# A change to a kernel

A Trainium2 kernel in Tile. Each change is traced through the code before it is run; then its result is given, and at the end why.

## The inputs

From the reference program:

~~~python
D_MODEL = 1024
BATCH = 1
SEQ = 1024
DEPTH = 1
DEC_BATCH = 8
DEC_SEQ = 1
PAST_LEN = 1024
PAGE_SIZE = 128
NSA_HEADS = 8
NSA_KV_HEADS = 2
NSA_GROUP = NSA_HEADS // NSA_KV_HEADS
HEAD_DIM = 64
NSA_WIDTH = NSA_HEADS * HEAD_DIM
KV_WIDTH = NSA_KV_HEADS * HEAD_DIM
CMP_BLOCK = 32
CMP_STRIDE = 16
CMP_RATIO = CMP_BLOCK // CMP_STRIDE
CMP_HIDDEN = 128
SEL_BLOCK = 64
SEL_RATIO = SEL_BLOCK // CMP_STRIDE
N_SEL = 16
WINDOW = 512
Q_BLOCK = 128
HG_HEADS = 4
HG_DIM = 128
HG_WIDTH = HG_HEADS * HG_DIM
HG_CHUNK = 64
MIX_WIDTH = NSA_WIDTH + HG_WIDTH
PLE_DIM = 256
EPS = 1e-6
NEG = -1e30
FORCE_BONUS = 1e6
IN_SPLITS = (('q_a', NSA_WIDTH), ('k_cmp', KV_WIDTH), ('v_cmp', KV_WIDTH), ('k_slc', KV_WIDTH), ('v_slc', KV_WIDTH),
             ('k_win', KV_WIDTH), ('v_win', KV_WIDTH), ('gate_a', 3 * NSA_HEADS), ('z_a', NSA_WIDTH),
             ('q_b', HG_WIDTH), ('f_b', HG_WIDTH), ('i_b', HG_WIDTH), ('z_b', HG_WIDTH))
_drawn_inputs = setup_inputs
def setup_inputs(seed: int = 0) -> dict:
    key = jax.random.key(seed)
    ks = jax.random.split(key, 24)
    f32 = jnp.float32
    n_pages = PAST_LEN // PAGE_SIZE
    n_used = DEC_BATCH * n_pages
    n_pool = n_used + max(1, n_used // 4)
    win_len = min(WINDOW, PAST_LEN)
    def nrm(k, shape, scale=1.0):
        return jax.random.normal(k, shape, f32) * scale
    page_table = jax.random.permutation(ks[0], n_pool)[:n_used].reshape(DEC_BATCH, n_pages).astype(jnp.int32)
    kv_tail = (2, NSA_KV_HEADS, HEAD_DIM)
    return {
        'x_prompt': nrm(ks[1], (BATCH, SEQ, D_MODEL)),
        'x_sample': nrm(ks[2], (DEC_BATCH, DEC_SEQ, D_MODEL)),
        'cache_cmp_kv': nrm(ks[3], (DEPTH, n_pool, PAGE_SIZE) + kv_tail),
        'cache_slc_kv': nrm(ks[4], (DEPTH, n_pool, PAGE_SIZE) + kv_tail),
        'cache_win_kv': nrm(ks[5], (DEPTH, DEC_BATCH, win_len) + kv_tail),
        'state_hgrn': nrm(ks[6], (DEPTH, DEC_BATCH, HG_HEADS, HG_DIM, HG_DIM), 0.3),
        'page_table': page_table,
        'p_prompt': nrm(ks[7], (DEPTH, BATCH, SEQ, PLE_DIM)),
        'p_sample': nrm(ks[8], (DEPTH, DEC_BATCH, DEC_SEQ, PLE_DIM)),
        'w_in': nrm(ks[9], (DEPTH, D_MODEL, IN_WIDTH), D_MODEL ** -0.5),
        'g_pre': 1.0 + nrm(ks[10], (DEPTH, D_MODEL), 0.1),
        'cmp_pe': nrm(ks[11], (DEPTH, 2, CMP_BLOCK, HEAD_DIM), 0.5),
        'cmp_w1': nrm(ks[12], (DEPTH, 2, CMP_BLOCK * HEAD_DIM, CMP_HIDDEN), (CMP_BLOCK * HEAD_DIM) ** -0.5),
        'cmp_b1': nrm(ks[13], (DEPTH, 2, CMP_HIDDEN), 0.01),
        'cmp_w2': nrm(ks[14], (DEPTH, 2, CMP_HIDDEN, HEAD_DIM), CMP_HIDDEN ** -0.5),
        'hg_lower': nrm(ks[15], (DEPTH + 1, HG_WIDTH), 0.5),
        'hg_norm': 1.0 + nrm(ks[16], (DEPTH, HG_DIM), 0.1),
        'w_out': nrm(ks[17], (DEPTH, MIX_WIDTH, D_MODEL), MIX_WIDTH ** -0.5),
        'g_post': 1.0 + nrm(ks[18], (DEPTH, D_MODEL), 0.1),
        'ple_proj': nrm(ks[19], (DEPTH, PLE_DIM, D_MODEL), PLE_DIM ** -0.5),
        'ple_gate': nrm(ks[20], (DEPTH, D_MODEL, D_MODEL), D_MODEL ** -0.5),
    }
def setup_inputs(seed=0):
    import zlib
    import numpy as np
    out = dict(_drawn_inputs(seed))
    spreads = {}
    factors = {'cmp_b1': 27.074}
    for name, (base, spread) in spreads.items():
        noise = np.random.default_rng([zlib.crc32(name.encode()), seed]).standard_normal(out[name].shape)
        drawn = base * np.exp(spread * noise) if base else spread * noise
        out[name] = __import__('jax').numpy.asarray(drawn.astype(out[name].dtype))
    for name, factor in factors.items():
        out[name] = (out[name] * factor).astype(out[name].dtype)
    return out
~~~

## The kernel

This version passes the check below. Parts that the changes do not touch are left out, as marked.

~~~python
from contextlib import ExitStack
import concourse.bass as bass
import concourse.tile as tile
from concourse import mybir
from concourse.masks import make_identity
F32 = mybir.dt.float32
F32R = mybir.dt.float32r
BF = mybir.dt.bfloat16
I32 = mybir.dt.int32
U8 = mybir.dt.uint8
AF = mybir.ActivationFunctionType
OP = mybir.AluOpType
# ... lines 13 to 24 left out
T = 1024
NB = 8
# ... lines 27 to 30 left out
class Kernel:
# ... lines 32 to 34 left out
    def pool(self, ctx, name, bufs=1, space=None, side=None):
# ... lines 36 to 40 left out
        return ctx.enter_context(self.tc.tile_pool(name=name, bufs=bufs, **kw))
    def mm(self, out, lhsT, rhs, start, stop):
        return self.nc.tensor.matmul(out, lhsT, rhs, start=start, stop=stop, skip_group_check=True)
# ... lines 44 to 47 left out
    def split(self, hi, lo, src, hi_eng, lo_eng):
        (hi_eng.copy if hi_eng is self.nc.scalar else hi_eng.tensor_copy)(hi, src)
        lo_eng.tensor_tensor(lo, src, hi.bitcast(F32), op=OP.subtract)
# ... lines 51 to 55 left out
    def packed(self, pool, tag, p, xp, w, nk, bufs=2):
        nc = self.nc
        width = p.shape[1]
        for k in range(nk):
            hi, lo = w(k)
# ... lines 61 to 88 left out
    def consts(self):
# ... lines 90 to 97 left out
        self.ident_r = cp.tile([128, 128], F32R, name="ident")
        self.ident = self.ident_r.bitcast(F32)
        self.kcS = cp.tile([128, NB + 1, 64], F32, name="kcS")
        ident = self.kcS[:, :2].rearrange("p a b -> p (a b)")
# ... lines 102 to 105 left out
        nc.vector.tensor_scalar(self.ones_r, self.ident, 0.0, 1.0, op0=OP.mult, op1=OP.add)
# ... lines 107 to 109 left out
        self.vcS = cp.tile([64, NB + 1, 128], F32, name="vcS")
# ... lines 111 to 122 left out
    def consts2(self, ctx, mp):
# ... lines 124 to 127 left out
        lo = tp.tile([128, 2, 4], F32, name="hg_lo")
# ... lines 129 to 162 left out
        wk = self.pool(ctx, "xwork", bufs=2)
# ... lines 164 to 202 left out
    def load_w(self, src, *parts):
# ... lines 204 to 206 left out
        for k in range(8):
# ... lines 208 to 212 left out
            hi = self.wpool.tile([128, 512], F32R, name="w_hi", bufs=9)[:, :width]
            lo = self.wpool.tile([128, 512], F32R, name="w_lo", bufs=9)[:, :width]
# ... lines 215 to 256 left out
    def project(self, ctx):
# ... lines 258 to 353 left out
        def ev_qa(f, ts, p):
            tu = zp.tile([128, 688], F32R, name="z_s", bufs=2)
            t, u = tu[:, :344], tu[:, 344:]
            self.split(t, u, p, nc.scalar, nc.vector)
# ... lines 358 to 379 left out
        self.units = [(qb, g, n % 2) for n, qb in enumerate(self.order) for g in range(2)]
# ... lines 381 to 384 left out
    def hgrn_sample(self):
# ... lines 386 to 390 left out
        for h in range(4):
            yield
            po = self.ps_t.tile([128, 512], F32, name="pt")[:32, :128]
# ... lines 394 to 396 left out
            S = hp.tile([128, NB, 128], F32, name="S0", tag="S")
# ... lines 398 to 400 left out
            bc = lambda t: t[:, h, :, None].to_broadcast([128, NB, 128])
            nc.vector.tensor_tensor(vb, vb, bc(k), op=OP.mult)
            nc.gpsimd.tensor_tensor(S, S, bc(f), op=OP.mult)
            nc.vector.tensor_tensor(S, S, vb, op=OP.add)
            nc.sync.dma_start(a["hgrn_state_sample"][0, :, h].rearrange("b k v -> k b v"), S)
            for b in range(NB):
                self.mm(po, qp[:, b], S[:, b], b == 0, b == NB - 1)
            if h:
                nc.vector.tensor_tensor(o, o, po, op=OP.add)
            else:
                nc.vector.tensor_copy(o, po)
# ... lines 412 to 414 left out
        nc.vector.tensor_scalar(ss, ss, 1.0 / 128, EPS, op0=OP.mult, op1=OP.add)
# ... lines 416 to 419 left out
        nc.tensor.transpose(pt, o, self.ident[:32, :32])
        oT = hp.tile([128, 32], F32, name="soT", bufs=1)
        nc.scalar.copy(oT, pt)
        nc.scalar.dma_start(self.oT_d[:, :, T:].rearrange("h v b -> v h b"), oT.rearrange("p (h b) -> p h b", b=NB))
    def hgrn_a(self, h, Q, K, F):
# ... lines 425 to 428 left out
        hi = hp.tile([128, T], F32R, name="QKh", tag="S")
        lo = hp.tile([128, T], F32R, name="QKl", tag="S")
        nc.gpsimd.tensor_tensor(QK, Q[:, :T], K[:, :T], op=OP.mult)
        self.split(hi, lo, QK, nc.scalar, nc.vector)
# ... lines 433 to 436 left out
        def summed(p, g):
            self.mm(p, self.ones_r, hi[:, g * 512:(g + 1) * 512], True, False)
            self.mm(p, self.ones_r, lo[:, g * 512:(g + 1) * 512], False, True)
            return p
        def diagonal(g):
            p = summed(self.ps_t.tile([128, 512], F32, name="pt"), g)
            nc.vector.copy_predicated(AT[:, 4 * g:4 * g + 4], self.lmask[0][:, None, :].to_broadcast([128, 4, 128]),
# ... lines 444 to 448 left out
        self.split(phi, plo, PR, nc.scalar, nc.vector)
        def quads():
# ... lines 451 to 454 left out
            for i in range(2):
                nc.vector.tensor_tensor(pr[:, i], q4[:, :, 2:], k4[:, :, i:i + 1].to_broadcast([128, T // 4, 2]), op=OP.mult)
            self.split(qh, ql, pr.rearrange("p s b t -> p (s b t)"), nc.scalar, nc.vector)
            for i in range(2):
# ... lines 459 to 462 left out
                nc.vector.copy_predicated(AT.rearrange("p a (b q) -> p a b q", q=4)[:, :, :, 2:],
                                          mk.to_broadcast([128, 8, 32, 2]), p.rearrange("p (a b t) -> p a b t", a=8, t=2))
        def pairs():
# ... lines 466 to 468 left out
            nc.vector.copy_predicated(AT[:, :, 1::2], self.lmask[1][:, None, 1::2].to_broadcast([128, 8, 64]),
# ... lines 470 to 472 left out
        for m in (1, 2, 4, 8, 16, 32, 64):
            for g in range(2):
# ... lines 475 to 481 left out
                elif m <= 8:
                    p = (self.ps_h if m < 8 else self.ps_b).tile([128, 512], F32, name="ph" if m < 8 else "pb").rearrange("p (a b) -> p a b", a=4)
                    for c in range(4):
                        cs = slice((4 * g + c) * 128, (4 * g + c + 1) * 128)
                        self.mm(p[:, c], K[:, cs], Q[:, cs], True, True)
                    if m < 8:
                        nc.vector.copy_predicated(AT[:, 4 * g:4 * g + 4],
                                                  self.lmask[m][:, None, :].to_broadcast([128, 4, 128]), p)
                    else:
                        pb[g] = p
                else:
# ... lines 493 to 498 left out
                    if m == 64:
                        nc.vector.copy_predicated(AT[:, 4 * g:4 * g + 4],
                                                  self.lmask[8][:, None, :].to_broadcast([128, 4, 128]), p)
            nb = n // 2
            Ev = E.rearrange("p (b two) -> p b two", two=2)
            Qv = Q[:, :T].rearrange("p (b two m) -> p b two m", two=2, m=m)
            Kv = K[:, :T].rearrange("p (b two m) -> p b two m", two=2, m=m)
            nc.vector.tensor_tensor(Qv[:, :, 1], Qv[:, :, 1], Ev[:, :, 0:1].to_broadcast([128, nb, m]), op=OP.mult)
            nc.gpsimd.tensor_tensor(Kv[:, :, 0], Kv[:, :, 0], Ev[:, :, 1:2].to_broadcast([128, nb, m]), op=OP.mult)
# ... lines 508 to 511 left out
    def hgrn_b(self, h, Q, K, E, AT):
        nc, hp, a, V = self.nc, self.hp, self.a, self.V
        vs = slice(h * 128, (h + 1) * 128)
        S = hp.tile([128, 8, 128], F32, name="S")
        for g in range(2):
            pk = self.ps_h.tile([128, 512], F32, name="ph").rearrange("p (a b) -> p a b", a=4)
            for c in range(4):
                nc.tensor.transpose(pk[:, c], K[:, (4 * g + c) * 128:(4 * g + c + 1) * 128], self.ident)
            kt = hp.tile([128, 4, 128], F32, name="kt", bufs=1)
            nc.scalar.copy(kt, pk)
# ... lines 522 to 524 left out
            for c in range(4):
# ... lines 526 to 528 left out
                else:
                    nc.vector.scalar_tensor_tensor(S[:, i], S[:, i - 1], E[:, i:i + 1], pu[:, c], op0=OP.mult, op1=OP.add)
# ... lines 531 to 533 left out
        for g in range(2):
            po = self.ps_h.tile([128, 512], F32, name="ph").rearrange("p (a b) -> p a b", a=4)
            first = None
            for c in range(4):
                i = 4 * g + c
                m = self.mm(po[:, c], AT[:, i], V[:, i, vs], c == 0, i == 0)
                if c:
                    self.after(m, first)
                else:
                    first = m
                if i:
                    self.after(self.mm(po[:, c], Q[:, i * 128:(i + 1) * 128], S[:, i - 1], False, True), first)
            nc.scalar.copy(O[:, 4 * g:4 * g + 4], po)
# ... lines 547 to 550 left out
        nc.vector.tensor_scalar(ss, ss, 1.0 / 128, EPS, op0=OP.mult, op1=OP.add)
        r = hp.tile([128, 8], F32, name="o_rs")
        self.rsqrt(hp, r, ss)
        nc.gpsimd.tensor_tensor(O, O, r[:, :, None].to_broadcast([128, 8, 128]), op=OP.mult)
        for g in range(2):
            pt = self.ps_t.tile([128, 512], F32, name="pt").rearrange("p (a b) -> p a b", a=4)
            for c in range(4):
                nc.tensor.transpose(pt[:, c], O[:, 4 * g + c], self.ident)
            ot = hp.tile([128, 512], F32, name="ot", bufs=1)
            nc.scalar.copy(ot, pt.rearrange("p c t -> p (c t)"))
# ... lines 561 to 583 left out
    def page_index(self, pool):
# ... lines 585 to 595 left out
        nc.vector.scalar_tensor_tensor(self.pidx, raw, 16.0, lane, op0=OP.mult, op1=OP.add)
# ... lines 597 to 601 left out
    def compress_setup(self, ctx):
# ... lines 603 to 605 left out
        for kv in range(2):
            hi = cp.tile([128, 16, 128], F32R, name=f"w1h{kv}", bufs=1)
            lo = cp.tile([128, 16, 128], F32R, name=f"w1l{kv}", bufs=1)
            for q in range(4):
                raw = cp.tile([128, 512], F32, name="w1r", bufs=2).rearrange("p (a b) -> p a b", a=4)
                nc.sync.dma_start(raw, a["cmp_w1"][0, kv, q * 512:(q + 1) * 512].rearrange("(c r) e -> r c e", r=128))
                self.split(hi[:, 4 * q:4 * q + 4], lo[:, 4 * q:4 * q + 4], raw, nc.scalar, nc.gpsimd)
            self.w1.append((hi, lo))
# ... lines 614 to 617 left out
        nc.scalar.dma_start(pe_t, a["cmp_pe"][0].rearrange("a (c two) d -> (a c) (two d)", two=2))
        pt = self.ps_t.tile([128, 512], F32, name="pt").rearrange("p (a b) -> p a b", a=4)
        nc.tensor.transpose(pt[:, 0, :32], pe_t, self.ident[:32, :32])
        self.pe = [cp.tile([128, 32], F32R, name=f"pe{i}", bufs=1) for i in range(2)]
        self.split(*self.pe, pt[:, 0, :32], nc.scalar, nc.vector)
        b1 = self.b1 = cp.tile([128, 2], F32, name="b1", bufs=1)
        nc.scalar.dma_start(b1, a["cmp_b1"][0].rearrange("a e -> e a"))
    def compress(self):
        nc, a = self.nc, self.a
        cp = self.zp
        X = [[cp.tile([128, 774], F32R, name=f"x{i}{j}", bufs=1) for j in range(2)] for i in range(2)]
        for x in X[0] + X[1]:
            nc.scalar.copy(x[:, 768:], self.ident[:, :6])
        src, acc = {}, {}
        def load(b0):
            for b in range(b0, b0 + 3):
# ... lines 634 to 639 left out
                for kv in range(2):
                    t = src[b, kv] = cp.tile([128, 2, 8, 64], F32, name=f"cr{kv}", tag="cr", bufs=5)
                    (nc.scalar.copy if kv else nc.vector.tensor_copy)(t, rv[:, 2 * kv:2 * kv + 2])
        def turn(b0, kv, jp):
            for g in range(2):
                pt = self.ps_h.tile([128, 512], F32, name="ph")[:, :384]
                for i in range(3):
                    j = 3 * g + i
                    nc.tensor.transpose(pt[:, i * 128:(i + 1) * 128],
                                        src[b0 + j // 2, kv][:, j % 2, 2 * jp:2 * jp + 2].rearrange("p j d -> p (j d)"),
                                        self.ident)
                gs = slice(g * 384, (g + 1) * 384)
                xh, xl = X[jp % 2]
                self.split(xh[:, gs], xl[:, gs], pt, nc.scalar, nc.vector)
# ... lines 654 to 656 left out
        def multiply(b0, kv, jp):
            n = 384 if b0 else 386
            if jp == 0:
                acc[0] = self.ps_b.tile([128, 512], F32, name="pb")[:, :n]
            hi1, lo1 = self.w1[kv]
            for off in range(4):
                c = 4 * off + jp
                f, l = jp == 0 and off == 0, jp == 3 and off == 3
                vh, vl = (x[:, off:off + 2 * n - 1:2] for x in X[jp % 2])
                self.mm(acc[0], hi1[:, c], vh, f, False)
                self.mm(acc[0], hi1[:, c], vl, False, False)
                self.mm(acc[0], lo1[:, c], vh, False, l)
            if jp == 3:
                if b0 == 0:
                    b1 = self.b1[:, kv:kv + 1]
                    nc.vector.tensor_tensor(b1, b1, acc[0][:, 384:385], op=OP.add)
                self.second(acc[0][:, :384].rearrange("p (i n) -> p i n", n=64)[:, :, :63], b0, kv)
# ... lines 674 to 682 left out
    def second(self, acc, b0, kv):
        nc, cp = self.nc, self.zp
        e = cp.tile([128, 512], F32, name="w1r", bufs=2)[:, :378].rearrange("p (i n) -> p i n", n=63)
        nc.scalar.activation(e, acc, AF.Sigmoid, bias=self.b1[:, kv:kv + 1])
        nc.vector.scalar_tensor_tensor(e, acc, self.b1[:, kv:kv + 1], e, op0=OP.add, op1=OP.mult)
        po = self.ps_t.tile([128, 512], F32, name="pt")
        if kv == 0:
            for g in range(2):
                self.mm(po[g * 64:(g + 1) * 64, :189].rearrange("p (i n) -> p i n", n=63), self.w2[:, 0], e[:, g::2], True, True)
            nc.vector.tensor_copy(self.kcS[:, b0:b0 + 3, :63], po[:, :189].rearrange("p (i n) -> p i n", n=63))
        else:
            for i in range(6):
                self.mm(po[:63, i * 64:(i + 1) * 64], e[:, i], self.w2[:, 1], True, True)
            nc.vector.tensor_copy(self.vcS[:63, b0:b0 + 3], po[:63, :384].rearrange("p (b c) -> p b c", b=3))
    def prompt_setup(self, ctx):
        nc, a, ap = self.nc, self.a, self.kvpool
        sp = self.pool(ctx, "kstage")
        self.KA, self.KB = {}, {}
        stage = lambda: sp.tile([128, 4, 128], F32, name="st", bufs=4)
        pcol = ap.tile([128, 1], F32, name="pcol")
        nc.gpsimd.iota(pcol, pattern=[[0, 1]], base=0, channel_multiplier=1, allow_small_or_imprecise_dtypes=True)
        cols = {}
        for r in range(64, 68):
            cols[r] = ap.tile([128, 1], F32, name=f"col{r}")
            nc.vector.tensor_scalar(cols[r], pcol, float(r), None, op0=OP.is_equal)
        cend = ap.tile([128, 64], F32, name="cend")
        nc.gpsimd.iota(cend, pattern=[[16, 64]], base=31, channel_multiplier=0, allow_small_or_imprecise_dtypes=True)
        aux = slice(64, 128)
        for br in range(3):
# ... lines 712 to 715 left out
        for half in range(2):
            hs = slice(half * 512, half * 512 + 512)
            pos = stage().rearrange("p a b -> p (a b)")
            nc.gpsimd.iota(pos, pattern=[[1, 512]], base=half * 512, channel_multiplier=0, allow_small_or_imprecise_dtypes=True)
            for br in range(2):
                for g in range(2):
                    nc.vector.tensor_scalar(self.KB[br, g][aux, hs], pos[aux], cols[64][aux], cols[65 + br][aux],
# ... lines 723 to 736 stand in the diff
                rows = self.kv_d[1 + br][hs].rearrange("(i p) c -> p i c", p=128)
                k = stage()
                nc.sync.dma_start(k, rows[:, :, :128])
                pt = self.ps_h.tile([128, 512], F32, name="ph")
                for i in range(4):
                    nc.tensor.transpose(pt[:, i * 128:(i + 1) * 128], k[:, i], self.ident)
                for g in range(2):
                    A, B = self.KA[br, g], self.KB[br, g]
                    src = pt[g * 64:g * 64 + 64]
                    nc.scalar.copy(B[0:64, hs], src)
                    nc.scalar.copy(A[64:128, hs], src)
                    nc.vector.tensor_tensor(A[0:64, hs], src, (A[64:128, hs] if g else B[0:64, hs]).bitcast(F32), op=OP.subtract)
                v = stage()
                nc.sync.dma_start(v, rows[:, :, 128:])
                sl = (slice(None), br, slice(4 * half, 4 * half + 4), slice(None), slice(0, 64))
                self.split(self.Vh[sl], self.Vl[sl], v.rearrange("p i (h d) -> p i h d", h=2), nc.scalar, nc.gpsimd)
# ... lines 753 to 757 left out
        nc.gpsimd.affine_select(mkw[:, :128], mkw[:, :128], pattern=[[1, 128]], compare_op=OP.is_ge, fill=-1e30, base=0,
                                channel_multiplier=-1)
        mkc = self.mkc = ap.tile([128, 120], F32, name="mkc")
        nc.gpsimd.memset(mkc, 0.0)
        nc.gpsimd.affine_select(mkc, mkc, pattern=[[-16, 120]], compare_op=OP.is_ge, fill=-1e30, base=16 * 56 - 31,
                                channel_multiplier=1)
        for g in range(2):
# ... lines 765 to 776 stand in the diff
            for i in range(2):
                Mp = self.Mp[g, i] = ap.tile([128, 4, 4], F32R, name=f"Mp{g}{i}")
                for hh in range(4):
                    nc.vector.tensor_scalar(Mp[:, hh, 0:1], pcol, 0.0, 8 * SLOPE[4 * g + hh], op0=OP.mult, op1=OP.add)
                if i == 0:
                    nc.gpsimd.memset(qx, 0.0)
                    for hh in range(4):
# ... lines 784 to 786 left out
                for hh in range(4):
                    nc.vector.tensor_scalar(QB[64:128, hh], self.ident[64:128], 0.0, 8 * SLOPE[4 * g + hh], op0=OP.mult, op1=OP.add)
    def ranges(self, qb):
        return [(0, qb), (max(0, qb - 4), qb)]
    def maxima(self, qb, g, i):
        nc, wk = self.nc, self.mw
        KB, Mp, QB = self.KB, self.Mp[g, i], self.QB[g, i]
        st = {}
        def queries():
            st["mx"] = wk.tile([128, 4, 5], F32, name="mx", bufs=3)
            qs = slice(qb * 128, qb * 128 + 128)
            QA = self.QA[g, i] = wk.tile([128, 4, 128], F32R, name="QA", bufs=3)
            for dst, src in ((QB[0:64], self.qh_d), (QA[0:64], self.qh_d), (QA[64:128], self.ql_d)):
                rows = src.rearrange("c p t -> (c p) t")[256 * g:256 * g + 256, qs]
# ... lines 801 to 803 left out
        def compressed():
# ... lines 805 to 809 left out
            nc.vector.tensor_tensor(mc, pm, self.mkc[:, None, 56 - 8 * qb:120 - 8 * qb].to_broadcast([128, 4, 64]), op=OP.add)
# ... lines 811 to 814 left out
        for br in range(2):
            k0, k1 = self.ranges(qb)[br][0] * 128, (qb + 1) * 128
            cut = [k0, k1] if k1 - k0 <= 512 else [k0, k0 + 512, k1]
            for hh in range(4):
                for c in range(len(cut) - 1):
                    def part(br=br, cut=cut, hh=hh, c=c):
                        mx = st["mx"]
                        w = cut[c + 1] - cut[c]
                        last = c == len(cut) - 2
# ... lines 824 to 826 left out
                        if last or br == 1:
                            mk = self.mks[:, 512 - w:] if last else self.mkw[:, :w]
                            junk = wk.tile([128, 512], BF, name="junk", bufs=1)[:, :w]
                            nc.vector.tensor_tensor_reduce(junk, pm, mk, 1.0, -1e30, op0=OP.add, op1=OP.max, accum_out=o)
# ... lines 831 to 833 left out
            def joined(br=br, two=len(cut) == 3):
                mx, dst = st["mx"], Mp[:, :, 1 + br]
                if two:
                    nc.vector.tensor_tensor(dst, mx[:, :, 2 * br], mx[:, :, 2 * br + 1], op=OP.max)
                nc.vector.tensor_scalar(dst, dst if two else mx[:, :, 2 * br], -1.0, None, op0=OP.mult)
            yield joined
        def aux():
# ... lines 841 to 843 left out
            nc.scalar.copy(QB[64:68], pt[:4].rearrange("p (h q) -> p h q", q=128))
        yield aux
    def branches(self, qb, g, i):
        nc, wk = self.nc, self.ap
        KA, KB, QA, QB = self.KA, self.KB, self.QA[g, i], self.QB[g, i]
        og = wk.tile([128, 4, 64], F32, name="og", bufs=3)
        for br in (2, 0, 1):
            k0, k1 = (0, 0) if br == 2 else self.ranges(qb)[br]
# ... lines 852 to 858 stand in the diff
                    self.mm(ps, KB[br, g][:, ks], QB, False, True)
                    P = wk.tile([128, 4, 128], F32, name="P", bufs=4)[:n]
                    nc.scalar.activation(P, ps, AF.Exp, scale=0.125)
                    keep = dict(compare_op=OP.is_ge, fill=0.0)
                    if br == 2:
                        nc.gpsimd.affine_select(P, P, pattern=[[0, 4], [1, 128]], base=qb * 128 - 31, channel_multiplier=-16, **keep)
                    elif kb == qb:
# ... lines 866 to 879 stand in the diff
                nc.scalar.copy(oT, acc)
                pt = self.ps_a.tile([128, 512], F32, name="pa").rearrange("p (h d) -> p h d", h=4)
                for hh in range(4):
                    nc.tensor.transpose(pt[:, hh, :65], oT[:, hh * 128:(hh + 1) * 128], self.ident[:65, :65])
                r = wk.tile([128, 4], F32, name="rden", bufs=2)
                nc.vector.tensor_scalar(r, pt[:, :, 64], 1e-30, None, op0=OP.max)
                nc.vector.reciprocal(r, r)
                gi = 12 * g + (0 if br == 2 else 1 + br)
                nc.vector.tensor_tensor(r, r, self.G[:, qb, gi:12 * g + 12:3], op=OP.mult)
                rb = r[:, :, None].to_broadcast([128, 4, 64])
                if br == 2:
                    nc.vector.tensor_tensor(og, pt[:, :, :64], rb, op=OP.mult)
                else:
                    t = wk.tile([128, 4, 64], F32, name="onrm", bufs=2)
                    nc.vector.tensor_tensor(t, pt[:, :, :64], rb, op=OP.mult)
                    nc.gpsimd.tensor_tensor(og, og, t, op=OP.add)
            yield output
        def store():
            nc.sync.dma_start(self.oa_d[qb * 128:qb * 128 + 128, g * 256:(g + 1) * 256], og.rearrange("p h d -> p (h d)"))
        yield store
    def sample_attention(self, ctx):
        nc, a = self.nc, self.a
        sp = self.pool(ctx, "samp", bufs=1, side="right")
        R = 64
        tpt = lambda: self.ps_t.tile([128, 512], F32, name="pt")
        Qb = sp.tile([128, NB, 8], F32, name="Qb")
        nc.gpsimd.memset(Qb, 0.0)
        Qv = Qb.rearrange("p b (g c two) -> p g two c b", g=2, two=2)
        Qs = sp.tile([128, 4, NB], F32, name="Qs")
        Ql = sp.tile([128, 4, NB], F32, name="Ql")
        nc.sync.dma_start(Qs, self.qh_d[:, :, T:].rearrange("c p b -> p c b"))
        nc.sync.dma_start(Ql, self.ql_d[:, :, T:].rearrange("c p b -> p c b"))
        nc.vector.tensor_tensor(Qs, Qs, Ql, op=OP.add)
# ... lines 913 to 915 left out
        Qp = sp.tile([128, NB, R], F32, name="Qp")
# ... lines 917 to 919 left out
        Qr = sp.tile([128, NB, 2 * R], F32R, name="Qr")
        self.split(Qr[:, :, :R], Qr[:, :, R:], Qp, nc.scalar, nc.vector)
        kvs = sp.tile([128, 512], F32, name="KT", bufs=4)[:NB]
        nc.sync.dma_start(kvs, self.kvs_d[:, 256:])
        pt = tpt()
        for i in range(4):
            nc.tensor.transpose(pt[:, i * NB:(i + 1) * NB], kvs[:, 128 * i:128 * i + 128], self.ident[:NB, :NB])
        nT = sp.tile([128, 4, NB], F32, name="nT")
        nc.vector.tensor_copy(nT, pt[:, :4 * NB].rearrange("p (i b) -> p i b", b=NB))
        pn = tpt()
        for br in range(2):
            pr = sp.tile([128, NB, 8], F32, name="pr", bufs=2)
            nc.vector.tensor_tensor(pr, Qb, nT[:, 2 * br, :, None].to_broadcast([128, NB, 8]), op=OP.mult)
            self.mm(pn[:R, br:br + 1], pr.rearrange("p b h -> p (b h)"), self.ones[:, :1], True, True)
        sn = sp.tile([R, 2], F32, name="sn")
# ... lines 935 to 937 left out
        gate = sp.tile([R, 3], F32, name="gate")
        nc.sync.dma_start(gate, gd.rearrange("b (h t) -> (b h) t", t=3))
        li = sp.tile([R, R], I32, name="li")
        lj = sp.tile([R, R], I32, name="lj")
        nc.gpsimd.iota(li, pattern=[[0, R]], base=0, channel_multiplier=1)
        nc.gpsimd.iota(lj, pattern=[[1, R]], base=0, channel_multiplier=0)
        sl = sp.tile([R, 1], I32, name="sl")
        nc.vector.tensor_scalar(sl, li[:, :1], 7, None, op0=OP.bitwise_and)
        nc.vector.tensor_scalar(sl, sl, -1.0, 126.0, op0=OP.mult, op1=OP.add)
# ... lines 947 to 950 left out
        GM = sp.tile([R, R], F32, name="GM")
        nc.vector.tensor_tensor(GM, li, lj, op=OP.is_equal)
        def softmax(s, sn_c, g_c, mx=None):
            m = sp.tile([R, 4], F32, name="sm", bufs=2)
# ... lines 955 to 960 left out
            if sn_c is not None:
                nc.scalar.activation(m[:, 2:3], sn_c, AF.Exp, bias=m[:, 0:1])
                nc.vector.tensor_tensor(m[:, 1:2], m[:, 1:2], m[:, 2:3], op=OP.add)
# ... lines 964 to 972 left out
        pc = tpt()
        for b in range(NB):
            self.mm(pc[:R, :63], Qp[:, b], self.kcS[:, b, :63], b == 0, b == NB - 1)
        sc = sp.tile([R, 68], F32, name="sc")
# ... lines 977 to 979 left out
        nc.vector.tensor_tensor(sc[:, :63], pc[:R, :63], sc[:, :63], op=OP.add)
        softmax(sc[:, :63], None, None)
        pi = tpt()
        self.mm(pi[:R, :63], GM, sc[:, :63], True, True)
        imp = sp.tile([R, 64], F32, name="imp")
        nc.vector.tensor_copy(imp[:, :63], pi[:R, :63])
        ps = sp.tile([R, 14], F32, name="psel")
        iv = [imp[:, 4 + k:min(63, 4 + k + 56):4] for k in range(5)]
        nc.vector.scalar_tensor_tensor(ps, iv[1], 2.0, iv[0], op0=OP.mult, op1=OP.add)
        for k in (2, 3):
            nc.vector.scalar_tensor_tensor(ps, iv[k], 2.0, ps, op0=OP.mult, op1=OP.add)
        nc.vector.tensor_tensor(ps, ps, iv[4], op=OP.add)
        ex = sp.tile([R, 2], F32, name="exb")
        bi = sp.tile([R, 16], F32, name="bi")
        nc.gpsimd.iota(bi, pattern=[[1, 16]], base=0, channel_multiplier=0, allow_small_or_imprecise_dtypes=True)
        nc.vector.tensor_reduce(ex[:, 0:1], ps, axis=AX.X, op=OP.min)
        nc.vector.scalar_tensor_tensor(ps, ps, ex[:, 0:1], bi[:, 1:15], op0=OP.is_equal, op1=OP.mult)
        nc.vector.tensor_reduce(ex[:, 1:2], ps, axis=AX.X, op=OP.max)
        nc.vector.tensor_scalar(bi, bi, ex[:, 1:2], -1e30, op0=OP.is_equal, op1=OP.mult)
        nc.vector.tensor_scalar(sc[:, :63], sc[:, :63], gate[:, 0:1], None, op0=OP.mult)
        pT = tpt()
        nc.tensor.transpose(pT[:63, :R], sc[:, :63], self.ident[:R, :R])
        PTc = sp.tile([64, R], F32, name="PTc")
        nc.vector.tensor_copy(PTc[:63], pT[:63, :R])
        PT, new = [], []
        VS = sp.tile([128, NB, 8, 128], F32, name="VS")
        def window(b0, kv):
            t = sp.tile([128, 8, 256], F32, name="sg", bufs=3).rearrange("p j (x c) -> p (j x) c", x=2)
            t = t.rearrange("p (b j) c -> p b j c", b=4)
            for b in range(b0, b0 + 4):
                nc.sync.dma_start(t[:, b - b0], a["cache_win_kv"][0, b, :, kv].rearrange("(p j) h d -> p j (h d)", j=4))
            return t
        K1 = sp.tile([128, NB, 512], F32, name="K1")
        def turned(rows):
            pt = self.ps_a.tile([128, 512], F32, name="pa")
            for j in range(4):
                nc.tensor.transpose(pt[:, j * 128:(j + 1) * 128], rows(j), self.ident)
            return pt
        def parts(src):
            hi, lo = (sp.tile([128, 512], F32R, name=f"KT{x}", tag="KT", bufs=4) for x in range(2))
            self.split(hi, lo, src, nc.scalar, nc.vector)
            return hi, lo
        for br in range(2):
            nj = 4 if br else 8
            s = sp.tile([R, nj, 128], F32, name=f"s{br}")
            nc.gpsimd.iota(s, pattern=[[1, nj], [nj, 128]], base=-128 * nj, channel_multiplier=0,
                           allow_small_or_imprecise_dtypes=True)
            nc.vector.tensor_scalar(s, s, slope, None, op0=OP.mult)
            if br == 0:
                sv = s.rearrange("p j (n r) -> p j n r", r=8)
                nc.vector.tensor_tensor(sv, sv, bi[:, None, :, None].to_broadcast([R, 8, 16, 8]), op=OP.add)
            mx = sp.tile([R, 2], F32, name="mx", bufs=2)
            for q in range(nj // 4):
                pr = tpt()
                for b in range(NB):
                    yield
                    if br == 1:
                        if b % 4 == 0:
                            wk = window(b, 0)
                        hi, lo = parts(turned(lambda j: wk[:, b % 4, j]))
                    elif q == 0:
                        kb = sp.tile([128, 8, 256], F32, name="sg", bufs=3)
                        self.gather(kb, a["cache_slc_kv"], b)
                        nc.sync.dma_start(VS[:, b], kb[:, :, 128:])
                        hi, lo = parts(turned(lambda j: kb[:, j, :128]))
                        nc.scalar.copy(K1[:, b], turned(lambda j: kb[:, 4 + j, :128]))
                    else:
                        hi, lo = parts(K1[:, b])
                    self.mm(pr, Qr[:, b], hi, b == 0, False)
                    self.mm(pr[:R], Qr[:, b, :R], lo, False, b == NB - 1)
                t = sp.tile([128, 512], F32, name="KT", bufs=4)[:R]
                nc.scalar.copy(t, pr[R:])
                sq = s[:, 4 * q:4 * q + 4].rearrange("p j k -> p (j k)")
                nc.gpsimd.tensor_tensor(sq, sq, t, op=OP.add)
                nc.vector.tensor_tensor_reduce(sq, pr[:R], sq, 1.0, -1e30, op0=OP.add, op1=OP.max, accum_out=mx[:, q:q + 1])
            if nj == 8:
                nc.vector.tensor_tensor(mx[:, 0:1], mx[:, 0:1], mx[:, 1:2], op=OP.max)
            m = softmax(s.rearrange("p j k -> p (j k)"), sn[:, br:br + 1], gate[:, 1 + br:2 + br], mx[:, 0:1])
            new.append(m)
            pT = tpt()
            for j in range(nj):
                nc.tensor.transpose(pT[:, j * R:(j + 1) * R], s[:, j], self.ident[:R, :R])
            p = sp.tile([128, nj, R], F32, name=f"PT{br}")
            nc.scalar.copy(p, pT[:, :nj * R].rearrange("p (j r) -> p j r", r=R))
            PT.append(p)
        WV = [window(b0, 1) for b0 in (0, 4)]
        o8 = sp.tile([128, NB, 512], F32, name="K1")[:8, :, :128]
        for b in range(NB):
            yield
            wv = WV[b // 4][:, b % 4]
            po = tpt()[:8, :128]
            bs = slice(b * 8, b * 8 + 8)
            self.mm(po, PTc[:63, bs], self.vcS[:63, b], True, False)
            for j in range(4):
                self.mm(po, PT[1][:, j, bs], wv[:, j], False, False)
            for j in range(8):
                self.mm(po, PT[0][:, j, bs], VS[:, b, j], False, j == 7)
            nc.vector.tensor_copy(o8[:, b], po)
        po = tpt()
        for b in range(NB):
            nc.tensor.transpose(po[:, b * 8:(b + 1) * 8], o8[:, b], self.ident[:8, :8])
        o = sp.tile([128, NB, 8], F32, name="o_s")
        nc.vector.tensor_copy(o, po[:, :R].rearrange("p (b h) -> p b h", h=8))
        for br in range(2):
            dg = sp.tile([R, R], F32, name="dg", bufs=2)
            nc.vector.tensor_scalar(dg, self.ident[:R, :R], new[br][:, 2:3], None, op0=OP.mult)
            pb = tpt()
            self.mm(pb[:, :R], self.ones[:R], dg, True, True)
            t = sp.tile([128, NB, 8], F32, name="pr", bufs=2)
            nc.vector.tensor_tensor(t, pb[:, :R].rearrange("p (b h) -> p b h", h=8),
                                    nT[:, 2 * br + 1, :, None].to_broadcast([128, NB, 8]), op=OP.mult)
            nc.vector.tensor_tensor(o, o, t, op=OP.add)
        ov = o.rearrange("p b (g c two) -> p g two c b", g=2, two=2)
# ... lines 1093 to 1102 left out
    def load_fw(self, src, half, ks, tag, bufs, pool=None):
        nc = self.nc
        out = {}
        for k in ks:
            raw = self.fw.tile([128, 512], F32, name="fw_raw", bufs=2)
            nc.sync.dma_start(raw, src[k * 128:(k + 1) * 128, half * 512:(half + 1) * 512])
            hi = (pool or self.fw).tile([128, 512], F32R, name=f"{tag}_hi", bufs=bufs)
            lo = (pool or self.fw).tile([128, 512], F32R, name=f"{tag}_lo", bufs=bufs)
            self.split(hi, lo, raw, nc.scalar, nc.vector)
            out[half, k] = (hi, lo)
        return out
    def finish(self, ctx):
        nc, a = self.nc, self.a
        wk = self.pool(ctx, "fwork", bufs=2)
        def product(p, xh, xl, w, half, nk):
            if p.shape[0] < 128:
                return self.packed(wk, "f_sg" if nk == 8 else "f_pk", p, xh, lambda k: w[half, k], nk, 2 if nk == 8 else 1)
            for k in range(nk):
                hi, lo = w[half, k]
                self.mm(p, xh[:, k], hi, k == 0, False)
                self.mm(p, xh[:, k], lo, False, False)
                self.mm(p, xl[:, k], hi, False, k == nk - 1)
            return p
        gp = wk.tile([128, D], F32, name="gpost", bufs=1)
        nc.scalar.dma_start(gp, a["g_post"].to_broadcast([128, D]))
        wg, wl, H = {}, {}, {}
        def tile(m, i):
            n = 128 if i < 8 else NB
            ts = slice(i * 128, i * 128 + n)
# ... lines 1132 to 1143 left out
            if i < 8:
# ... lines 1145 to 1147 left out
                for c in range(4):
                    nc.tensor.transpose(pt[:, c], oa[:, c * 128:(c + 1) * 128], self.ident)
# ... lines 1150 to 1153 left out
            for q, t in enumerate((zt, zb)):
                self.split(yh[:, 4 * q:4 * q + 4], yl[:, 4 * q:4 * q + 4], t, nc.scalar, nc.vector)
# ... lines 1156 to 1162 left out
            for half in range(2):
# ... lines 1164 to 1169 left out
                pms.append(pm)
            s1 = wk.tile([128, 1], F32, name="f_s1")[:n]
            nc.vector.tensor_tensor(s1, ss[:, 0:1], ss[:, 1:2], op=OP.add)
            nc.vector.tensor_scalar(s1, s1, 1.0 / D, EPS, op0=OP.mult, op1=OP.add)
            r = wk.tile([128, 1], F32, name="f_rs")[:n]
            self.rsqrt(wk, r, s1)
            for half in range(2):
                hs = slice(half * 512, half * 512 + 512)
                nc.vector.scalar_tensor_tensor(h[:, hs], pms[half], r, gp[:n, hs], op0=OP.mult, op1=OP.mult)
            nc.gpsimd.tensor_tensor(h, h, x, op=OP.add)
# ... lines 1180 to 1183 left out
        def gate(m, i):
            n = 128 if i < 8 else NB
            ts = slice(i * 128, i * 128 + n)
# ... lines 1187 to 1192 left out
            for q in range(2):
                pt = self.ps_h.tile([128, 512], F32, name="ph").rearrange("p (c t) -> p c t", c=4)[:, :, :n]
                for c in range(4):
                    k = 4 * q + c
                    nc.tensor.transpose(pt[:, c], h[:, k * 128:(k + 1) * 128], self.ident[:n, :n])
                self.split(hh[:, 4 * q:4 * q + 4], hl[:, 4 * q:4 * q + 4], pt, nc.scalar, nc.vector)
            pt = self.ps_h.tile([128, 512], F32, name="ph").rearrange("p (c t) -> p c t", c=4)[:, :2, :n]
            for c in range(2):
                nc.tensor.transpose(pt[:, c], p[:, c * 128:(c + 1) * 128], self.ident[:n, :n])
            ph = wk.tile([128, 2, 128], F32R, name="phi")[:, :, :n]
            pl = wk.tile([128, 2, 128], F32R, name="plo")[:, :, :n]
            self.split(ph, pl, pt, nc.scalar, nc.vector)
# ... lines 1205 to 1211 left out
            for half in range(2):
                hs = slice(half * 512, half * 512 + 512)
# ... lines 1214 to 1220 left out
                (nc.vector if m == 8 else nc.gpsimd).tensor_tensor(sg, sg, h[:, hs], op=OP.add)
# ... lines 1222 to 1264 left out
~~~

## The check

Each version is built for the chip and then run in the instruction-level simulator with its race detector on. The run must end, and the outputs must be finite and agree with the reference within bounds. A version can fail by a data race, a semaphore race, a deadlock, NaN or inf, wrong values, a read of memory that it has not written, or a refusal by the build. The simulator fills memory that was never written with NaN and refuses most reads of bytes that still belong to an earlier tile. Tile gives a tile its slot at its first write; tiles of one tag take their slots in the order in which the code first writes them, while other ready work may be reordered; a deadlock over slots is found when the kernel is built. The race detector takes semaphore waits and drains, with what follows from them, as order. Queue order serves between TensorE's matmuls and transposes, except in the row-tile case below; on another engine it does not order a compute instruction's write after an earlier compute instruction's read, whatever the distance. It also counts as data races, when nothing orders them, two engines on one PSUM bank and 32-partition quadrant, reads included; two matmuls from different row tiles of one tiling mode into one bank and quadrant; and two Pool instructions in which different Q7 cores both read or both write the same 16 partitions, the cores being counted from each operand's start partition. A wait on an engine's compute instruction covers its earlier compute instructions. Most reads of SBUF or PSUM bytes last written under another tensor's name are refused, padding included.

## Change 1, to the kernel above

~~~diff
--- before.py
+++ after.py
@@ -723,14 +723,15 @@
                                             op0=OP.mult, op1=OP.add)
         self.Vh = ap.tile([128, 2, 8, 2, 65], F32R, name="Vh")
         self.Vl = ap.tile([128, 2, 8, 2, 65], F32R, name="Vl")
-        self.vch = ap.tile([64, 2, 65], F32R, name="vch")
+        self.vch = ap.tile([128, 2, 65], F32R, name="vch")
         self.vcl = ap.tile([64, 2, 65], F32R, name="vcl")
         one = ap.tile([128, 2, 32], F32, name="one")
         for v, val in ((self.Vh, 1.0), (self.Vl, 0.0)):
             nc.gpsimd.memset(one[:, 0 if val else 1], val)
             nc.vector.tensor_copy(v[:, :, :, :, 64], one[:, 0 if val else 1].rearrange("p (a b c) -> p a b c", a=2, b=8))
-        for v, i in ((self.vch, 0), (self.vcl, 1)):
-            nc.vector.tensor_copy(v[:, :, 64], one[:64, i, :2])
+        nc.vector.tensor_copy(self.vch, one[:, 1, :1, None].to_broadcast([128, 2, 65]))
+        nc.vector.tensor_copy(self.vcl, one[:64, 1, :1, None].to_broadcast([64, 2, 65]))
+        nc.vector.tensor_copy(self.vch[:, :, 64], one[:, 0, :2])
         for half in range(2):
             hs = slice(half * 512, half * 512 + 512)
             for br in range(2):
@@ -765,12 +766,14 @@
             A, B = self.KA[2, g], self.KB[2, g]
             nc.vector.tensor_scalar(B[aux], cend[aux], cols[64][aux], cols[67][aux], op0=OP.mult, op1=OP.add)
             nc.vector.tensor_scalar(B[0:64, 63:64], pcol[0:64], 0.0, None, op0=OP.mult)
+            nc.vector.tensor_scalar(A[:, 63:64], pcol, 0.0, None, op0=OP.mult)
             src = self.kcS[g * 64:g * 64 + 64, NB, :63]
             nc.scalar.copy(B[0:64, :63], src)
             nc.scalar.copy(A[64:128, :63], src)
             nc.vector.tensor_tensor(A[0:64, :63], src, (A[64:128, :63] if g else B[0:64, :63]).bitcast(F32), op=OP.subtract)
-        self.split(self.vch[:63, :, :64], self.vcl[:63, :, :64], self.vcS[:63, NB].rearrange("p (h d) -> p h d", h=2),
-                   nc.scalar, nc.vector)
+        vc = self.vcS[:63, NB].rearrange("p (h d) -> p h d", h=2)
+        nc.scalar.copy(self.vch[64:127, :, :64], vc)
+        self.split(self.vch[:63, :, :64], self.vcl[:63, :, :64], vc, nc.scalar, nc.vector)
         self.Mp, self.QB, self.QA, self.nblk = {}, {}, {}, 0
         for g in range(2):
             qx = stage()[:4]
@@ -852,7 +855,7 @@
             acc = self.ps_b.tile([128, 512], F32, name="pb")[:65]
             for kb in range(k0, k1 + 1):
                 def block(br=br, kb=kb, first=kb == k0, last=kb == k1, acc=acc):
-                    n = 8 * qb + 7 if br == 2 else 128
+                    n = 64 if br == 2 else 128
                     ks = slice(kb * 128, kb * 128 + n)
                     ps = self.ps_h.tile([128, 512], F32, name="ph")[:n].rearrange("p (h q) -> p h q", q=128)
                     self.mm(ps, KA[br, g][:, ks], QA, True, False)
@@ -866,14 +869,19 @@
                         nc.gpsimd.affine_select(P, P, pattern=[[0, 4], [1, 128]], base=0, channel_multiplier=-1, **keep)
                     elif br == 1 and kb == qb - 4:
                         nc.gpsimd.affine_select(P, P, pattern=[[0, 4], [-1, 128]], base=0, channel_multiplier=1, **keep)
-                    Ph = wk.tile([128, 4, 128], F32R, name="Ph", bufs=3)[:n]
-                    Pl = wk.tile([128, 4, 128], F32R, name="Pl", bufs=3)[:n]
+                    PH = wk.tile([128, 4, 128], F32R, name="Ph", bufs=3)
+                    Ph = PH[:n]
+                    Pl = PH[64:] if br == 2 else wk.tile([128, 4, 128], F32R, name="Pl", bufs=3)
                     self.nblk += 1
                     self.split(Ph, Pl, P, nc.scalar if self.nblk % 3 else nc.vector, nc.gpsimd if self.nblk % 3 else nc.vector)
-                    vh, vl = (c[:n, g] if br == 2 else v[:, br, kb, g] for c, v in ((self.vch, self.Vh), (self.vcl, self.Vl)))
-                    self.mm(acc, vh, Ph, first, False)
-                    self.mm(acc, vl, Ph, False, False)
-                    self.mm(acc, vh, Pl, False, last)
+                    if br == 2:
+                        self.mm(acc, self.vcl[:, g], Ph, True, False)
+                        self.mm(acc, self.vch[:, g], PH, False, True)
+                    else:
+                        vh, vl = self.Vh[:, br, kb, g], self.Vl[:, br, kb, g]
+                        self.mm(acc, vh, Ph, first, False)
+                        self.mm(acc, vl, Ph, False, False)
+                        self.mm(acc, vh, Pl, False, last)
                 yield block
             def output(br=br, acc=acc):
                 oT = wk.tile([128, 512], F32, name="oT", bufs=2)[:65]
~~~

### Trace

1. Hunks in the diff's order.
   - `vch` grows from 64 to 128 partitions at the same bytes per partition. `vch` and `vcl` are filled whole with 0, then column 64 of `vch` with 1.
   - `A[:, 63:64]`, the last column of `KA[2, g]`, is set to 0.
   - `vch[64:127, :, :64]` receives a ScalarE copy of `vc`. The split of `vc` into `vch[:63]` and `vcl[:63]` stays.
   - For br 2, `n` becomes 64 in place of `8 * qb + 7`.
   - For br 2, `Pl` becomes `PH[64:]` in place of a tile of tag `Pl`, and three matmuls become two.

2. Constants. Does every byte of `vch` have a writer before the PE reads all 128 rows? `one[:, 1]` is memset to 0.0 in the loop's second pass and `one[:, 0]` to 1.0 in its first, and both stand above the new copies. `one[:, 1, :1, None]` is [128,1,1], broadcast to [128,2,65], so all 130 elements of each row are written. Then `vch[:, :, 64]` takes `one[:, 0, :2]`, a [128,2] operand of ones. `vcl` is zero everywhere, column 64 included, which equals its former `one[:64, 1, :2]`. Every row has a writer under its own name, and Tile tracks the overlapping writes.

3. Values of `vch`. Rows 0–62 hold hi(V), row 63 is 0, rows 64–126 hold hi(V) again and row 127 is 0; column 64 is 1 throughout. Both hi copies go through `nc.scalar.copy` into F32R, so they agree bit for bit. The copy reads partitions 0–62 and writes 64–126, 63 lanes from start 64. The printed `nc.scalar.copy(A[64:128, :63], src)` with g = 0 makes the same kind of move, and `vcS[:63, NB]` is written by `second`. The operand fits the engine and the tile.

4. Column 63 of A. `B[aux]` takes the 64-wide `cend`, so B has 64 columns. The allocation of A is in lines left out; the changed line asks for column 63 of it. `pcol` covers 128 partitions and is finite, so `pcol * 0.0` is 0. A[:, :63] is written below on both halves. B has columns 0–62 in rows 0–63, column 63 as zero, and the aux rows whole. With n = 64, neither slice holds an unwritten byte.

5. Scores by hand. `ks` is 0:64 for each qb, because kb = 0. `ps` is [64,4,128], one bank of 512 fp32. For qb = 0 the row count rises from 7 to 64, for qb = 3 from 31 to 64, for qb = 7 from 63 to 64. Do the extra rows reach the sum? The select keeps `qb*128 - 31 + q - 16*p >= 0`. At qb = 0, q = 127: p = 6 gives 0 and is kept, p = 7 gives -16 and is filled with 0. At qb = 7, q = 127: 896 - 31 + 127 = 992, so p = 62 gives 0 and p = 63 gives -16. Row 63 is always filled with 0, as is every row that was formerly cut off.

6. Magnitude before the select. Row 64 of B is cend and its QB factor is 8*SLOPE, so after scale 0.125 the bias is SLOPE*cend minus the query's maximum over visible keys. Formerly the last key's cend was at most 128qb+127, an overshoot of 127 positions. At qb = 0 the overshoot is now up to 1039. SLOPE's values are in lines left out. With a slope of 0.5 the exponent would be in the hundreds and Exp would give inf in those rows of P. Does that inf travel? The next access to P is `affine_select(P, P, ..., fill=0.0)`, which replaces rather than multiplies, and step 5 shows that each such element lies on the filled side. The split reads P after it, so no inf - inf is formed and no inf meets the PE. A simulator that stopped at an intermediate inf would stop here; the stated test is that outputs be finite. Queries t < 31 have no visible key even in the old code, and their maximum comes from -1e30 fills unless lines 811–814 bound it. This remains a risk, not a shown failure.

7. The split. With `nblk % 3` nonzero, ScalarE writes `PH[:64]` and Pool computes `PH[64:] = P - Ph`; otherwise VectorE does both. Inputs P and Ph both start at partition 0, the output at 64; on VectorE the two SBUF inputs share a quadrant. On Pool all operands have 64 partitions. By the check's own rule the cores count from each operand's start, so cores 0–3 read 0–63 and write 64–127.

8. Does another Pool instruction touch those 16-partition groups with other cores? `affine_select` works on P from partition 0 with cores 0–3, and the subtraction reads it with the same cores. No Pool instruction writes the hi part of a `Ph` tile: hi engines are ScalarE and VectorE. When a slot turns to br 0, Pool reads Ph[64:128] with cores 4–7, after a ScalarE rewrite that waits for the old readers and writer. The only Pool writes to the slot's upper half use cores 0–3. Within the slot, no pair of differing cores both reads or both writes one group.

9. PE. `mm(acc, vcl[:, g], Ph, True, False)` has K = 64, M = 65, N = 512; `mm(acc, vch[:, g], PH, False, True)` has K = 128. The second reads all 128 rows of PH, 64 by the hi engine and 64 by the lo engine, so none is unwritten. Both operands start at row 0, so they are not different row tiles of one mode, and queue order serves. The Trainium skill's PSUM page says the first matmul with the clearing flag resets the bits of the bank's written quadrants and later ones add; both write the same 65 partitions. The sum is lo(V)·Ph + hi(V)·Ph + hi(V)·Pl, the former three products. Column 64 gives the sum of Ph + Pl, as before.

10. Slots. br 2 has one kb, so first and last both hold. Tag `Ph` keeps 3 slots and one tile per block; tag `Pl` loses one user. For br 0 and 1, PH[:128] and an unsliced Pl are the old shapes. The tile's upper and lower halves are written before its matmul and released by it, so no circular wait appears.

11. Weighing. The riskiest new access is Exp over keys far in the future, which may be inf. `affine_select` with fill 0.0 closes it before any arithmetic use. The shifted Pool write into `PH[64:]` meets no write by differing cores within its slot, and the algebra is unchanged. The forecast is a pass, with an intermediate inf as the leading doubt.

Verdict before the run: it passes the check (chance of passing: 63 in 100).

### Result

The version produced NaN or inf.

~~~text
NonfiniteError: dt.float32@ph_6053_set:[[512, 64], [1, 512]]_acted has 1465 nonfinite elements, 4.4708251953125%
~~~

## Trying a fix

Step 6 found it: `ph_6053`, 64 partitions by 512, gives 1465 nonfinite elements as the activation's output. The simulator stops there, before the select. Exp must skip rows past `8 * qb + 7`; zeros there keep `P` whole for the 64-row select and split.

~~~diff
--- before.py
+++ after.py
@@ -862,5 +862,8 @@
                     self.mm(ps, KB[br, g][:, ks], QB, False, True)
                     P = wk.tile([128, 4, 128], F32, name="P", bufs=4)[:n]
-                    nc.scalar.activation(P, ps, AF.Exp, scale=0.125)
+                    live = 8 * qb + 7 if br == 2 else n
+                    if br == 2:
+                        nc.gpsimd.memset(P, 0.0)
+                    nc.scalar.activation(P[:live], ps[:live], AF.Exp, scale=0.125)
                     keep = dict(compare_op=OP.is_ge, fill=0.0)
                     if br == 2:
~~~

Exp again sees exactly the rows it saw in the passing kernel, and the memset supplies the others with finite values under `P`'s own name. The select fills those rows anyway, so the sums stay equal. Memset and select both start at partition 0 and use the same Pool cores. No space is added. The remaining risks are the earlier first write of `P`, now on Pool, and a race in the shifted `PH[64:]` write that the stop hid. Chance of passing: 84 in 100.

The patched version passed the check.

The run confirms that Exp stays finite on the live rows and that the zeroed `P` rows serve the select, the split and both matmuls; the patched version was not run on a chip. It is a cure: the infinities are no longer formed. "Exp must skip rows" is too strong, since bounding its input would also do. The 64-row scores and two matmuls stay; given up is that br 2's Exp could start without waiting for a Pool memset.

## Why change 1 failed

By the stated check a version fails by NaN or inf, and the message applies this to the activation's own result, so a later fill comes too late. Before the change `n = 8 * qb + 7` kept out of Exp the keys that end after the query block: at qb = 0 the last `cend` it saw was 127. Whether a chip is harmed was not run: by the code's arithmetic every such element is filled before use.

The trace in hindsight. Step 6 found the cause and then set it aside. It foresaw that Exp "would give inf" for a large slope, and rested on "the stated test is that outputs be finite". That reading was too narrow: the check also says that a version fails by "NaN or inf", without limiting that to the outputs. The step even noted that a simulator that stopped at an intermediate inf "would stop here", yet step 11 still forecast a pass.

The printed code sufficed to see the danger: the earlier code fed Exp only 8·qb + 7 rows, and the select stands after Exp. At qb = 0 the query at position 31 sees one compressed key, ending at 31, while the last added row ends at 1039, a distance of 1008. A float32 Exp overflows above about 88, so, leaving the scores themselves aside, a slope above roughly 0.09 is enough. This takes the subtracted maximum to be over the visible keys, as the printed `mkc` suggests; lines 811 to 814, in its computation, are left out. SLOPE's values are left out too, so the heads that overflow cannot be counted.

Step 5's mask arithmetic recounts correctly; it shows that the inf is discarded, not that none is formed. The same arithmetic lets the patched version put zeros in the cut-off rows without changing a sum.

To carry over. When a change widens the rows fed to Exp and leaves the masking after it, bound the largest exponent over the added rows. A later select with fill 0.0 does not help where the checker tests the activation's own result.
